# A change to a kernel

A Trainium2 kernel in Tile for eight cores. Each change is traced through the code before it is run; then its result is given, and at the end why.

## The inputs

From the reference program:

~~~python
D_MODEL = 2048
BATCH = 1
SEQ = 512
DEPTH = 1
CHUNK = 64
Q_BLOCK = 128
HEAD_DIM = 128
N_HEADS = 4
BRANCH_W = N_HEADS * HEAD_DIM
N_BRANCH = 3
LEFT_CHUNKS = 8
BAND = (LEFT_CHUNKS + 1) * CHUNK
MAX_REL = 128
N_REL = 2 * MAX_REL + 1
QKVG_COLS = N_BRANCH * 4 * BRANCH_W
IN_COLS = QKVG_COLS + N_HEADS + N_BRANCH * D_MODEL
EPS = 1e-6
NEG = -1e30
kernel_name = "hybrid_fox_chunkrel_stickbreak_gated"
_drawn_inputs = setup_float32
def setup_float32(seed: int = 0) -> dict:
    key = jax.random.key(0)
    ks = jax.random.split(key, 10)
    f32 = jnp.float32
    x = jax.random.normal(ks[0], (BATCH, SEQ, D_MODEL), f32)
    norm_g = 1.0 + 0.02 * jax.random.normal(ks[1], (DEPTH, D_MODEL), f32)
    w_in = jax.random.normal(ks[2], (DEPTH, D_MODEL, IN_COLS), f32) * D_MODEL ** -0.5
    b_f = 3.0 + 0.1 * jax.random.normal(ks[3], (DEPTH, N_HEADS), f32)
    b_gate = 0.02 * jax.random.normal(ks[4], (DEPTH, N_BRANCH * D_MODEL), f32)
    qk_norm_g = 1.0 + 0.02 * jax.random.normal(ks[5], (DEPTH, 4, HEAD_DIM), f32)
    rel_bias = 0.5 * jax.random.normal(ks[6], (DEPTH, N_HEADS, N_REL), f32)
    w_up = jax.random.normal(ks[7], (DEPTH, N_BRANCH, BRANCH_W, D_MODEL), f32) * BRANCH_W ** -0.5
    w_out = jax.random.normal(ks[8], (DEPTH, D_MODEL, D_MODEL), f32) * D_MODEL ** -0.5
    return {"x": x, "norm_g": norm_g, "w_in": w_in, "b_f": b_f, "b_gate": b_gate,
            "qk_norm_g": qk_norm_g, "rel_bias": rel_bias, "w_up": w_up, "w_out": w_out}
def setup_float32(seed=0):
    import zlib
    import numpy as np
    out = dict(_drawn_inputs(seed))
    spreads = {}
    factors = {'norm_g': 7.098, 'b_f': 22.229, 'b_gate': 8.0, 'qk_norm_g': 8.0, 'rel_bias': 3.167}
    for name, (base, spread) in spreads.items():
        noise = np.random.default_rng([zlib.crc32(name.encode()), seed]).standard_normal(out[name].shape)
        drawn = base * np.exp(spread * noise) if base else spread * noise
        out[name] = __import__('jax').numpy.asarray(drawn.astype(out[name].dtype))
    for name, factor in factors.items():
        out[name] = (out[name] * factor).astype(out[name].dtype)
    return out
def setup_inputs():
    return {k: jnp.asarray(v).astype(jnp.bfloat16) for k, v in setup_float32(0).items()}
~~~

## The kernel

This version passes the check below.

~~~python
import numpy as np
import concourse.bass as bass
from concourse import mybir
from concourse.libnrt import (
    PhysicalAddress,
    get_dma_mask_from_physical,
    logical_to_physical_core_id,
)
from concourse.kernels.custom_comms.operand import DstId, remote_transfer
F32 = mybir.dt.float32
BF = mybir.dt.bfloat16
HF = mybir.dt.float16
ACT = mybir.ActivationFunctionType
OP = mybir.AluOpType
NEG = -1e30
G8 = [list(range(8))]
EPS = 1e-6
RS = 128.0 ** -0.25
def input_shard_spec():
    q = ("core_b", "hbm")
    return {
        "b_f": (None, q),
        "rel_bias": (None, q, None),
        "w_up": (None, None, None, q),
        "w_out": (None, None, q),
    }
def _phys(arm, rank):
    base = arm.logical - arm.logical % 8
    return logical_to_physical_core_id(base + rank, arm.node_id_4, trn_type="TRN2")
def _engines(mask, taken, n):
    free = [e for e in range(16) if (mask & ~taken) >> e & 1][:n]
    assert len(free) == n, (hex(mask), hex(taken), n)
    return sum(1 << e for e in free)
def transmit(tc, cc, parts):
    for arm in tc.SwitchCoreId([mybir.EngineType.Pool], n=256):
        me = arm.logical % 8
        for recv, (plan, n_in, dst_all) in zip(cc.sems, parts):
            transfers, taken = [], 0
            for t, src, dst, per in plan(me):
                pd = _phys(arm, t)
                m = _engines(get_dma_mask_from_physical(arm.pa.phys, pd), taken, per)
                taken |= m
                pa = PhysicalAddress.from_phys(pd)
                transfers.append(
                    remote_transfer(
                        dst_ids=[DstId(rid=pa.rid, pnc=pa.pnc)],
                        dma_engine_mask=m,
                        remote_sem=recv.sem,
                        src=src,
                        dst=dst,
                    )
                )
            cc.remote_dma_fused(transfers)
        for recv, (plan, n_in, dst_all) in zip(cc.sems, parts):
            if n_in(me):
                cc.wait_inc(recv, n_in(me), acquire=[dst_all], expected_ns=3000)
def collective(tc, name, dsts):
    return tc.collective(replica_groups=G8, shared_outs=dsts, sems=len(dsts), stream=name)
def send(tc, name, *parts):
    with collective(tc, name, [p[2] for p in parts]) as cc:
        transmit(tc, cc, parts)
def kernel(tc, ins, outs):
    nc = tc.nc
    x, w_in = ins["x"], ins["w_in"]
    out = outs[0]
    table = np.array([[NEG, 0.0], [0.0, 1.0]], np.float32)
    etab = nc.inline_tensor(table)
    text = nc.dram_tensor("text_ext", [1, 512], BF)
    with (
        tc.sbuf_pool(name="c", bufs=1) as cp,
        tc.sbuf_pool(name="s", bufs=2) as sp,
        tc.sbuf_pool(name="w", bufs=3) as wp,
        tc.psum_pool(name="mm", bufs=3) as pm,
        tc.psum_pool(name="lg", bufs=2) as plg,
        tc.psum_pool(name="tr", bufs=2) as ptr,
        tc.psum_pool(name="sm", bufs=1) as psm,
    ):
        zero = cp.tile([128, 512], BF, name="zero")
        nc.vector.memset(zero[:], 0.0)
        def eye(dt, name, anti=False):
            t = cp.tile([128, 128], dt, name=name)
            nc.gpsimd.memset(t[:], 0.0)
            nc.gpsimd.affine_select(
                out=t[:], in_=t[:], compare_op=OP.not_equal, fill=1.0,
                base=-127 if anti else 0, pattern=[[1 if anti else -1, 128]], channel_multiplier=1,
            )
            return t
        mhalf = cp.tile([128, 4], F32, name="mhalf")
        nc.vector.memset(mhalf[:], -0.5)
        idh, idb = eye(HF, "idh"), eye(BF, "idb")
        wv = w_in[0].rearrange("(k p) c -> p k c", p=128)
        wf = cp.tile([128, 16, 4], BF, name="wf")
        nc.scalar.dma_start(out=wf[:], in_=wv[:, :, 6144:6148], allow_slow_non_contiguous=True)
        rows = cp.tile([16, 2, 128], BF, name="rows")
        nc.scalar.dma_start(out=rows[:, 0, :], in_=ins["norm_g"][0].rearrange("(k p) -> k p", p=128))
        nc.scalar.preload_act_table_set("natural_log_exp_and_others")
        pid = nc.sync.partition_id()
        he = nc.sync.snap(pid // 4)
        bulk = []
        def load(depth, **kw):
            d = nc.sync.dma_start(**kw)
            if len(bulk) >= depth:
                tc.add_manual_dep(
                    d.ins, bulk[-depth].ins.name,
                    mybir.DependencyInfo(mybir.DependencyClass.Sync, mybir.DependencyReason.DATA),
                    reason="bound the bytes queued on the DMA engines",
                )
            bulk.append(d)
        xt = cp.tile([128, 2, 2048], BF, name="xt")
        xv = x[0].rearrange("(e b p) c -> p e b c", p=128, b=2)
        for b, c, w in ((0, 0, 1024), (0, 1024, 1024), (1, 0, 2048)):
            load(9, out=xt[:, b, c:c + w], in_=xv[:, bass.ds(he, 1), b, c:c + w].rearrange("p e c -> p (e c)"))
        hp = nc.sync.snap(pid % 4)
        rel = [hp] + [nc.sync.snap((hp + i) % 4) for i in (1, 2, 3)]
        oth = nc.sync.snap(1 - he)
        cN = nc.sync.snap(oth * 512 + hp * 128)
        cP = nc.sync.snap(he * 512 + hp * 128 + 1024)
        def snap(eng):
            r = eng.partition_id()
            e = eng.snap(r // 4)
            return e, eng.snap(1 - e), r
        _, ho_a, pa = snap(nc.scalar)
        hp_a = nc.scalar.snap(pa % 4)
        wq = {}
        order = (2, 0, 1)
        wg = {}
        def load_gate(n, depth, a=0, w=512, step=4):
            if a == 0:
                wg[n] = cp.tile([128, 16, 512], BF, name=f"wg{n}", tag=f"wg{n}")
            for k in range(0, 16, step):
                load(depth, out=wg[n][:, k:k + step, a:a + w],
                     in_=wv[:, k:k + step, bass.ds(hp * 512 + (6148 + n * 2048 + a), w)])
        bfb = cp.tile([128, 1], BF, name="bfb")
        nc.gpsimd.dma_start(out=bfb[:], in_=ins["b_f"][:, :].broadcast_to([128, 1]))
        tcb = cp.tile([128, 1], BF, name="tcb")
        rb = ins["rel_bias"]
        nc.gpsimd.dma_start(out=tcb[:], in_=rb[0, :, 256:257].broadcast_to([128, 1]))
        nc.gpsimd.dma_start(out=text[:, 0:257], in_=rb[0, :, :])
        nc.gpsimd.dma_start(out=text[:, 257:512].rearrange("a b -> b a"), in_=rb[0, :, 256:257].broadcast_to([255, 1]))
        load_gate(2, 5)
        nc.sync.dma_start(
            out=rows[0:2, 1, :],
            in_=ins["qk_norm_g"][0].rearrange("(i o) p -> o i p", o=2)[bass.ds(oth, 1)].rearrange("o i p -> (o i) p"),
        )
        gb = cp.tile([4, 3, 128], BF, name="gb")
        nc.sync.dma_start(
            out=gb[:],
            in_=ins["b_gate"][0].rearrange("(n q t p) -> q t n p", n=3, q=4, p=128)[bass.ds(hp, 1)]
            .rearrange("q t n p -> (q t) n p"),
        )
        em = cp.tile([128, 2], F32, name="em")
        nc.sync.dma_start(out=em[:], in_=etab[bass.ds(he, 1), :].broadcast_to([128, 2]))
        load_gate(0, 9, 0, 384, 8)
        for n in order:
            wq[n] = wp.tile([128, 16, 257], BF, name=f"wq{n}", tag="w")
            if n == 2:
                nc.scalar.copy(wq[2][:, :, 256:257], wf[:, :, bass.ds(hp_a, 1)])
            for k in range(0, 16, 4):
                for j, c in enumerate((cN, cP)):
                    load(7 if n == 2 else 5 if n != 1 else 3, out=wq[n][:, k:k + 4, j * 128:(j + 1) * 128], in_=wv[:, k:k + 4, bass.ds(c + n * 2048, 128)])
        hank = cp.tile([128, 256], BF, name="hank")
        nc.sync.dma_start(out=hank[:], in_=bass.AP(text, 1, [[1, 128], [1, 256]]))
        load_gate(0, 2, 384, 128)
        load_gate(1, 2)
        tri = cp.tile([128, 128], BF, name="tri")
        dA = cp.tile([128, 128], F32, name="dA")
        ss = cp.tile([128, 2, 3], F32, name="ss")
        rr = cp.tile([128, 2], F32, name="rr")
        dg = cp.tile([128, 2, 128], HF, name="dg")
        jk = cp.tile([128, 2, 2048], BF, name="jk")
        hn = [[cp.tile([128, 8, 256], HF, name=f"hn{h}{i}") for i in range(2)] for h in range(2)]
        cols = cp.tile([128, 16], F32, name="cols")
        def stats(b):
            r = rr[:, b:b + 1]
            cuts = (0, 768, 1408) if b else (0, 1024, 1408)
            for i in range(2):
                nc.scalar.activation(jk[:, 0, cuts[i]:cuts[i + 1]], xt[:, b, cuts[i]:cuts[i + 1]], ACT.Square,
                                     accum_out=ss[:, b, i:i + 1])
            last = xt[:, b, cuts[2]:2048]
            nc.vector.tensor_tensor_reduce(jk[:, 1, cuts[2]:2048], last, last, 1.0, 2048 * EPS, OP.mult, OP.add,
                                           ss[:, b, 2:3])
            nc.gpsimd.tensor_scalar(r, ss[:, b, 0:1], ss[:, b, 1:2], ss[:, b, 2:3], OP.add, OP.add)
            nc.gpsimd.tensor_tensor(r, r, mhalf[:, 0:1], OP.pow)
        def diag(b):
            nc.vector.tensor_scalar(dg[:, b, :], idh[:], rr[:, b:b + 1], 2048.0 ** 0.5, OP.mult, OP.mult)
        def flip(i, b, k, on_act):
            pt = (ptr if i % 2 else plg).tile([128, 4, 128], F32, name="tr" if i % 2 else "lg")
            for j in range(4):
                nc.tensor.matmul(pt[:, j, :], xt[:, b, (k + j) * 128:(k + j + 1) * 128], dg[:, b, :],
                                 start=True, stop=True, skip_group_check=True)
            dst = hn[1][k // 8][:, k % 8:k % 8 + 4, b * 128:(b + 1) * 128]
            if on_act:
                for j in range(4):
                    nc.scalar.activation(dst[:, j, :], pt[:, j, :], ACT.Copy, scale=cols[:, k + j:k + j + 1])
            else:
                step = 2 if b == 0 and k == 0 else 4
                for j in range(0, 4, step):
                    nc.vector.tensor_tensor(dst[:, j:j + step, :], pt[:, j:j + step, :],
                                            cols[:, k + j:k + j + step].unsqueeze(2).broadcast_to([128, step, 128]), OP.mult)
        qsc = cp.tile([128, 2], F32, name="qsc")
        hb = cp.tile([128, 12], F32, name="hb")
        bB = [cp.tile([128, 512], BF, name=f"bB{q}") for q in range(2)]
        kv = [cp.tile([128, 2, 2, 512], HF, name=f"kv{n}") for n in range(3)]
        def slot(n, e, h, a, b):
            return kv[n][:, bass.ds(e, 1), h, a:b].rearrange("p e c -> p (e c)")
        th = cp.tile([128, 3, 2, 4, 128], HF, name="th")
        pg = {}
        def gate_mm(n, dt, k, a=0, w=256):
            key = (n, dt) if (n, dt) == (0, 3) else (n, dt // 2)
            if key not in pg:
                pg[key] = pm.tile([128, 512], F32, name="mm")
            d = dt % 2
            nc.tensor.matmul(pg[key][:, d * 256 + a:d * 256 + a + w], wg[n][:, k, dt * 128:(dt + 1) * 128],
                             hn[1][k // 8][:, k % 8, a:a + w], start=(k == 0 and a == 0 and (d == 0 or n == 0 and dt == 3)),
                             stop=(k == 15 and (d == 1 or n == 0 and dt == 2)), skip_group_check=True)
        def gate_out(n, dt):
            d = dt % 2
            nc.scalar.activation(th[:, n, :, dt, :], pg[(n, dt) if (n, dt) == (0, 3) else (n, dt // 2)][:, d * 256:d * 256 + 256].rearrange("p (b s) -> p b s", b=2),
                                 ACT.Tanh, bias=hb[:, n * 4 + dt:n * 4 + dt + 1], scale=0.5)
        def gate_units(n):
            def unit(p, k):
                def run():
                    for kk in (k, k + 1):
                        gate_mm(n, p, kk)
                    if k == 14 and p:
                        if p == 1:
                            gate_out(n, 0)
                        gate_out(n, p)
                return run
            return [unit(p, k) for p in range(4) for k in range(0, 16, 2)]
        def gate_units_tb(n, tb):
            def unit(dt, k):
                def run():
                    d = dt % 2
                    if d == 0 and k == 0:
                        pg[n, tb, dt // 2] = (plg if dt or tb else pm).tile([128, 2, 128], F32, name="lg" if dt or tb else "mm")
                    pt = pg[n, tb, dt // 2]
                    for kk in range(k, k + 4):
                        nc.tensor.matmul(pt[:, d, :], wg[n][:, kk, dt * 128:(dt + 1) * 128],
                                         hn[1][kk // 8][:, kk % 8, tb * 128:tb * 128 + 128], start=(d == 0 and kk == 0),
                                         stop=(d == 1 and kk == 15), skip_group_check=True)
                    if k == 12 and d:
                        for e in range(2):
                            nc.scalar.activation(th[:, n, tb, dt - 1 + e, :], pt[:, e, :], ACT.Tanh,
                                                 bias=hb[:, n * 4 + dt - 1 + e:n * 4 + dt + e], scale=0.5)
                return run
            return [unit(dt, k) for dt in range(4) for k in range(0, 16, 4)]
        pp = {}
        s4 = cp.tile([128, 2, 4], F32, name="s4")
        qk = {}
        ff = cp.tile([128, 4], F32, name="ff")
        def units_c():
            n = 2
            def unit(h, k):
                def run():
                    if k == 0:
                        pp[n, h, 0] = (pm if h else plg).tile([128, 256], F32, name="mm" if h else "lg")
                        pp[n, h] = (plg if h else psm).tile([128, 2, 129], F32, name="lg" if h else "sm")
                    pa, pb = pp[n, h, 0], pp[n, h]
                    nc.tensor.matmul(pa[:], wq[n][:, k, 0:128], hn[h][k // 8][:, k % 8, :],
                                     start=(k == 0), stop=(k == 15), skip_group_check=True)
                    for b in range(2):
                        nc.tensor.matmul(pb[:, b, :], hn[h][k // 8][:, k % 8, b * 128:(b + 1) * 128],
                                         wq[n][:, k, 128:257], start=(k == 0 and b == 0), stop=(k == 15 and b == 1),
                                         skip_group_check=True)
                    if k == 15:
                        nc.vector.tensor_scalar(kv[n][:, 0, h, 0:256], pa[:], RS, None, OP.mult)
                        nc.scalar.copy(kv[n][:, 0, h, 256:512].bitcast(BF).rearrange("p (b d) -> p b d", b=2), pb[:, :, 0:128])
                        if h == 0:
                            exchange(n)
                        nc.vector.tensor_scalar(ff[:, 2 * h:2 * h + 2], pb[:, :, 128], bff[:], None, OP.add)
                return run
            return [unit(h, k) for h in (1, 0) for k in range(16)]
        def units_ab(n):
            def unit(h, k):
                def run():
                    if k == 0:
                        pp[n, h] = pm.tile([128, 512], F32, name="mm")
                    ps = pp[n, h]
                    for b in range(2):
                        nc.tensor.matmul(ps[:, b * 256:b * 256 + 256], hn[h][k // 8][:, k % 8, b * 128:(b + 1) * 128],
                                         wq[n][:, k, 0:256], start=(k == 0 and b == 0), stop=(k == 15 and b == 1),
                                         skip_group_check=True)
                    if k == 15:
                        pv = ps[:].rearrange("p (b c d) -> p b c d", b=2, c=2)
                        sl = s4[:, n, 2 * h:2 * h + 2]
                        jq = sp.tile([128, 2, 128], BF, name="jq")
                        nc.scalar.activation(jq[:, 0], pv[:, 0, 0, :], ACT.Square, accum_out=sl[:, 0:1])
                        nc.scalar.activation(jq[:, 1], pv[:, 1, 0, :], ACT.Square, accum_out=sl[:, 1:2])
                        nc.gpsimd.tensor_scalar(sl, sl, 1.0 / 128, EPS, OP.mult, OP.add)
                        nc.gpsimd.tensor_tensor(sl, sl, mhalf[:, 0:2], OP.pow)
                        nc.scalar.copy(kv[n][:, 0, h, 256:512].bitcast(BF).rearrange("p (b d) -> p b d", b=2), pv[:, :, 1, :])
                return run
            return [unit(h, k) for h in range(2) for k in range(16)]
        def scale_qk(n, h):
            pv = pp[n, h][:].rearrange("p (b c d) -> p b c d", b=2, c=2)
            qk[n, h] = sp.tile([128, 2, 128], HF, name="qk")
            nc.vector.tensor_tensor(qk[n, h][:], pv[:, :, 0, :],
                                    s4[:, n, 2 * h:2 * h + 2].unsqueeze(2).broadcast_to([128, 2, 128]), OP.mult)
        def flip_qk(n, h):
            pt = ptr.tile([128, 2, 128], HF, name="tr")
            for b in range(2):
                nc.tensor.transpose(pt[:, b, :], qk[n, h][:, b, :], idh[:])
            nc.vector.tensor_scalar(kv[n][:, 0, h, 0:256], pt[:].rearrange("p b s -> p (b s)"), qsc[:, n:n + 1], None, OP.mult)
            if h:
                exchange(n)
        def exchange(n):
            own, got = kv[n][:, 0], kv[n][:, 1]
            def plan(me):
                if me < 4:
                    return [(me + 4, own[:, 1], got[:, 0], 4), (me + 4, own[:, 0], got[:, 1], 4)]
                return [(me - 4, own[:, 0], got[:, 1], 8)]
            send(tc, f"kv{n}", (plan, lambda me: 8, got))
        sp4 = cp.tile([128, 4], F32, name="sp4")
        bA = [cp.tile([128, 512], F32, name=f"bA{q}") for q in range(2)]
        bff = cp.tile([128, 1], F32, name="bff")
        spl = cp.tile([128, 3, 4], BF, name="spl")
        def forget():
            fa = sp.tile([128, 4], F32, name="fa")
            nc.scalar.activation(fa[:], ff[:], ACT.Abs)
            nc.scalar.activation(fa[:], fa[:], ACT.Exp, scale=-1.0)
            nc.scalar.activation(fa[:], fa[:], ACT.Ln, bias=1.0)
            nc.vector.tensor_scalar(ff[:], ff[:], -1.0, 0.0, OP.mult, OP.max)
            nc.vector.tensor_tensor(sp4[:], ff[:], fa[:], OP.add)
            for i in range(3):
                nc.vector.tensor_copy(spl[:, i, :], sp4[:])
                if i < 2:
                    nc.vector.tensor_tensor(sp4[:], sp4[:], spl[:, i, :], OP.subtract)
        def forget_bias():
            pc = plg.tile([128, 4, 128], F32, name="lg")
            for b in range(4):
                for i in range(3):
                    nc.tensor.matmul(pc[:, b, :], spl[:, i, b:b + 1].broadcast_to([128, 128]), tri[:],
                                     start=(b == 0 and i == 0), stop=(b == 3 and i == 2), skip_group_check=True)
            tt = sp.tile([128, 4], F32, name="tt")
            nc.vector.tensor_copy(tt[:], pc[:, :, 127])
            nc.vector.tensor_scalar(bA[0][:, 128:256], pc[:, 1, :], tt[:, 1:2], em[:, 0:1], OP.subtract, OP.add)
            nc.vector.tensor_tensor(bA[0][:, 256:384], pc[:, 2, :], dA[:], OP.add)
            nc.vector.tensor_tensor(tt[:, 0:1], tt[:, 0:1], tt[:, 1:2], OP.add)
            nc.vector.tensor_copy(bA[1][:, 256:384], pc[:, 2, :])
            nc.vector.tensor_scalar(bA[0][:, 0:128], pc[:, 0, :], tt[:, 0:1], em[:, 0:1], OP.subtract, OP.add)
            nc.vector.scalar_tensor_tensor(bA[1][:, 384:512], pc[:, 3, :], tt[:, 2:3], dA[:], OP.add, OP.add)
            nc.gpsimd.tensor_copy(bA[1][:, 0:256], bA[0][:, 0:256])
        ysT = [cp.tile([128, 4, 256], BF, name=f"ysT{n}") for n in range(3)]
        Pt, PTt, po, sct, yq = {}, {}, {}, {}, {}
        def logits(n, q):
            nk = 384 + 128 * q
            lg = plg.tile([128, 512], F32, name="lg")
            for h, w in ((0, 256), (1, nk - 256)):
                nc.tensor.matmul(lg[:, 256 * h:256 * h + w], slot(n, ho_t, 1, q * 128, q * 128 + 128),
                                 slot(n, he_t, h, 0, w), start=True, stop=True, skip_group_check=True)
            P = Pt[n, q] = sp.tile([128, 512], HF, name="P")
            z = sp.tile([128, 512], F32, name="z")
            if n == 2:
                t = sp.tile([128, 512], F32, name="t")
                R = sp.tile([128, 516], F32, name="R")
                nc.gpsimd.memset(R[:, nk:nk + 1], 1.0)
                nc.scalar.activation(z[:, 0:nk], lg[:, 0:nk], ACT.Sigmoid)
                nc.vector.tensor_tensor(z[:, 0:nk], z[:, 0:nk], iC[q][:, 0:nk], OP.mult)
                nc.vector.tensor_scalar(t[:, 0:nk], z[:, 0:nk], -1.0, 1.0, OP.mult, OP.add)
                nc.vector.tensor_tensor_scan(R[:, 0:nk][:, ::-1], t[:, 0:nk][:, ::-1], zero[:, 0:nk], 1.0, OP.mult, OP.add)
                nc.vector.tensor_tensor(P[:, 0:nk], z[:, 0:nk], R[:, 1:nk + 1], OP.mult)
            else:
                b = bA if n == 0 else bB
                mx = sp.tile([128, 1], F32, name="mx")
                sm = sp.tile([128, 1], F32, name="smt")
                sct[n, q] = sm
                nc.vector.tensor_tensor_reduce(z[:, 0:nk], lg[:, 0:nk], b[q][:, 0:nk], 1.0, -3e38, OP.add, OP.max, mx[:])
                nc.vector.tensor_scalar(mx[:], mx[:], -1.0, None, OP.mult)
                nc.scalar.activation(P[:, 0:nk], z[:, 0:nk], ACT.Exp, bias=mx[:], accum_out=sm[:])
        def flip_p(n, q):
            nb = 3 + q
            pt = ptr.tile([128, 4, 128], HF, name="tr")
            for j in range(nb):
                nc.tensor.transpose(pt[:, j, :], Pt[n, q][:, j * 128:(j + 1) * 128], idh[:])
            PTt[n, q] = sp.tile([128, 4, 128], HF, name="PT")
            nc.scalar.copy(PTt[n, q][:, 0:nb, :], pt[:, 0:nb, :])
        def values(n, q):
            nb = 3 + q
            if q == 0:
                po[n] = psm.tile([128, 2, 128], F32, name="sm")
                yq[n] = sp.tile([128, 2, 128], BF, name="yq")
            o = po[n][:, q, :]
            for j in range(nb):
                c = 256 + j % 2 * 128
                nc.tensor.matmul(o, PTt[n, q][:, j, :], slot(n, he_t, j // 2, c, c + 128).bitcast(BF),
                                 start=(j == 0), stop=(j == nb - 1), skip_group_check=True)
            tg = sp.tile([128, 128], F32, name="tg")
            c = 256 + q * 128
            nc.scalar.activation(tg[:], slot(n, ho_a, 1, c, c + 128).bitcast(BF), ACT.Tanh, scale=0.5)
            nc.vector.scalar_tensor_tensor(tg[:], tg[:], 1.0, slot(n, ho_v, 1, c, c + 128).bitcast(BF), OP.add, OP.mult)
            if n != 2:
                nc.vector.reciprocal(sct[n, q][:], sct[n, q][:])
            if n == 2:
                nc.vector.tensor_tensor(yq[n][:, q, :], o, tg[:], OP.mult)
            else:
                nc.vector.scalar_tensor_tensor(yq[n][:, q, :], o, sct[n, q][:], tg[:], OP.mult, OP.mult)
        def group(me):
            return [me // 4 * 4 + (me + i) % 4 for i in (1, 2, 3)]
        def branch_out(n):
            pt = ptr.tile([128, 2, 128], BF, name="tr")
            for q in range(2):
                nc.tensor.transpose(pt[:, q, :], yq[n][:, q, :], idb[:])
            nc.vector.tensor_copy(ysT[n][:, 0, :], pt[:].rearrange("p b s -> p (b s)"))
            send(tc, f"ys{n}", (lambda me: [(t, ysT[n][:, 0], ysT[n][:, (me - t) % 4], 5) for t in group(me)],
                               lambda me: 15, ysT[n][:, 1:4]))
        ENG = mybir.EngineType
        warm = pm.tile([128, 512], F32, name="mm")
        def heat(n):
            for _ in range(n):
                nc.tensor.matmul(warm[:], zero[:, 0:128], zero[:], start=True, stop=True)
        def small_constants():
            pt = ptr.tile([128, 16], BF, name="tr")
            nc.tensor.transpose(pt[:, 0:2], rows[0:2, 1, :], idb[0:2, 0:2])
            for n in range(3):
                nc.tensor.transpose(pt[:, 2 + 4 * n:6 + 4 * n], gb[:, n, :], idb[0:4, 0:4])
            nc.vector.tensor_scalar(qsc[:], pt[:, 0:2], RS, None, OP.mult)
            nc.vector.tensor_scalar(hb[:], pt[:, 2:14], 0.5, None, OP.mult)
        rcv = [cp.tile([128, 8, 256], BF, name=f"rcv{j}") for j in range(4)]
        uc = units_c()
        g0 = gate_units(0)
        with tc.manual_schedule(engines={ENG.Activation, ENG.DVE, ENG.PE, ENG.Pool}):
            with collective(tc, "hn", [t[:] for t in hn[0]]) as cc:
                ho_v = snap(nc.vector)[1]
                heat(7)
                pt = ptr.tile([128, 16], BF, name="tr")
                nc.tensor.transpose(pt[:], rows[:, 0, :], idb[0:16, 0:16])
                nc.vector.tensor_copy(cols[:], pt[:])
                heat(11)
                he_t, ho_t, _ = snap(nc.tensor)
                stats(0)
                diag(0)
                stats(1)
                for i, (b, k, on_act) in enumerate(((0, 0, 0), (0, 4, 1), (0, 8, 0), (0, 12, 1))):
                    flip(i, b, k, on_act)
                diag(1)
                for k in range(4):
                    for dt in range(4):
                        gate_mm(2, dt, k, 0, 128)
                for i, (b, k, on_act) in enumerate(((1, 0, 0), (1, 4, 1), (1, 8, 0), (1, 12, 0))):
                    flip(i, b, k, on_act)
                ida = eye(BF, "ida", True)
                nc.gpsimd.memset(tri[:], 1.0)
                nc.gpsimd.affine_select(out=tri[:], in_=tri[:], compare_op=OP.is_ge, fill=0.0,
                                        base=0, pattern=[[1, 128]], channel_multiplier=-1)
                nc.gpsimd.memset(dA[:], 0.0)
                nc.gpsimd.affine_select(out=dA[:], in_=dA[:], compare_op=OP.is_ge, fill=NEG,
                                        base=0, pattern=[[-1, 128]], channel_multiplier=1)
                iC = [cp.tile([128, 512], BF, name=f"iC{q}") for q in range(2)]
                for q in range(2):
                    nc.gpsimd.memset(iC[q][:], 1.0)
                    nc.gpsimd.tensor_scalar(iC[q][:, 0:256], iC[q][:, 0:256], em[:, 1:2], None, OP.mult)
                    o = 256 + 128 * q
                    nc.gpsimd.affine_select(out=iC[q][:, o:o + 128], in_=iC[q][:, o:o + 128], compare_op=OP.is_gt, fill=0.0,
                                            base=0, pattern=[[-1, 128]], channel_multiplier=1)
                tcf = cp.tile([128, 1], F32, name="tcf")
                nc.gpsimd.tensor_tensor(tcf[:], tcb[:], em[:, 0:1], OP.add)
                nc.gpsimd.tensor_scalar(bB[0][:, 0:128], zero[:, 0:128], tcf[:], None, OP.add)
                nc.gpsimd.tensor_scalar(bB[1][:, 0:256], zero[:, 0:256], tcf[:], None, OP.add)
                nc.vector.tensor_copy(bff[:], bfb[:])
                for j in range(4):
                    nc.gpsimd.memset(rcv[j][:].rearrange("p r c -> p (r c)").bitcast(F32), 0.0)
                nc.gpsimd.tensor_copy(jk[0:1, 0, 0:1], wq[2][0:1, 4, 0:1])
                def half(i):
                    return lambda me: [((me + 4) % 8, hn[1][i][:], hn[0][i][:], 8)], lambda me: 8, hn[0][i][:]
                transmit(tc, cc, (half(0), half(1)))
        def rel_bias_tiles():
            pt = ptr.tile([128, 2, 128], BF, name="tr")
            for j in range(2):
                nc.tensor.transpose(pt[:, j, :], hank[:, j * 128:(j + 1) * 128], ida[:])
            toep = cp.tile([128, 2, 128], F32, name="toep")
            nc.vector.tensor_copy(toep[:], pt[:])
            nc.gpsimd.tensor_scalar(bB[0][:, 128:256], toep[:, 1, :], em[:, 0:1], None, OP.add)
            nc.gpsimd.tensor_copy(bB[1][:, 256:384], toep[:, 1, :])
            for q in range(2):
                o = 256 + 128 * q
                nc.gpsimd.tensor_copy(bB[q][:, o:o + 128], toep[:, 0, :])
                nc.gpsimd.memset(bB[q][0:64, o + 64:o + 128], NEG)
        wu = cp.tile([128, 4, 3, 512], BF, name="wu", tag="wg2")
        wuv = ins["w_up"][0].rearrange("n (h p) c -> p h n c", p=128)
        for i in range(4):
            load(2, out=wu[:, i], in_=wuv[:, bass.ds(rel[i], 1)].rearrange("p h n c -> p (h n) c"))
        wo = []
        xr = cp.tile([128, 2, 512], BF, name="xr")
        def load_wo():
            wo.extend(wp.tile([128, 2, 4, 512], BF, name=f"wo{i}", tag="w") for i in range(2))
            wov = ins["w_out"][0].rearrange("(r t p) c -> p r t c", p=128, r=4)
            for i in range(4):
                load(2, out=wo[i // 2][:, i % 2], in_=wov[:, bass.ds(rel[i], 1)].rearrange("p r t c -> p (r t) c"))
            nc.sync.dma_start(
                out=xr[:].rearrange("p b (e c) -> p e b c", e=1), in_=xv[:, bass.ds(he, 1), :, bass.ds(hp * 512, 512)]
            )
        mT = [cp.tile([128, 4, 4, 128], BF, name=f"mT{tb}") for tb in range(2)]
        acc = [cp.tile([128, 3, 512], F32, name=f"acc{tb}") for tb in range(2)]
        ob = [cp.tile([128, 256], BF, name=f"ob{j}") for j in range(4)]
        def up(tb, n, d0=0, nd=4):
            ps = pm.tile([128, 512], F32, name="mm")
            for d in range(nd):
                for i in range(4):
                    nc.tensor.matmul(ps[:, d * 128:(d + 1) * 128], wu[:, i, n, (d0 + d) * 128:(d0 + d + 1) * 128],
                                     ysT[n][:, i, tb * 128:(tb + 1) * 128], start=(i == 0), stop=(i == 3),
                                     skip_group_check=True)
            w = slice(d0 * 128, (d0 + nd) * 128)
            nc.vector.scalar_tensor_tensor(acc[tb][:, n, w], th[:, n, tb].rearrange("p d s -> p (d s)")[:, w], 1.0,
                                           ps[:, 0:nd * 128], OP.add, OP.mult)
            if n == 0:
                nc.vector.tensor_tensor(acc[tb][:, 0], acc[tb][:, 0], acc[tb][:, 2], OP.add)
            elif n == 1:
                nc.vector.tensor_tensor(mT[tb][:, 0].rearrange("p d s -> p (d s)")[:, w], acc[tb][:, 0, w],
                                        acc[tb][:, 1, w], OP.add)
        def merge(tb):
            for dh in range(2):
                up(tb, 1, 2 * dh, 2)
            send(tc, f"mg{tb}", (lambda me: [(t, mT[tb][:, 0], mT[tb][:, (me - t) % 4], 5) for t in group(me)],
                                lambda me: 15, mT[tb][:, 1:4]))
        def out_block(tb):
            pso = [pm.tile([128, 512], F32, name="mm") for _ in range(2)]
            for h, far in ((0, 0), (0, 1), (1, 0), (1, 1)) if tb else ((0, 0), (1, 0), (0, 1), (1, 1)):
                for i in ((1, 2, 3) if far else (0,)):
                    for dt in range(4):
                        nc.tensor.matmul(pso[h][:, 0:256], mT[tb][:, i, dt, :],
                                         wo[i // 2][:, i % 2, dt, h * 256:h * 256 + 256],
                                         start=(i == 0 and dt == 0), stop=(i == 3 and dt == 3))
                if far:
                    w = slice(256 * h, 256 * h + 256)
                    nc.vector.scalar_tensor_tensor(ob[2 * tb + h][:], pso[h][:, 0:256], 0.25, xr[:, tb, w], OP.mult, OP.add)
            def piece(j):
                def plan(me):
                    return [(0, ob[j][:], rcv[j][:, me], 8) if me else (0, ob[j][0:16, :], rcv[j][0:16, 0], 8)]
                return plan, lambda me: 0 if me else 64, rcv[j][:]
            send(tc, f"out{tb}", piece(2 * tb), piece(2 * tb + 1))
            dst = [out[0, e * 256 + tb * 128:e * 256 + (tb + 1) * 128, :].rearrange("p (r c) -> p r c", r=4)
                   for e in range(2)]
            for h in range(2):
                nc.sync.dma_start(out=dst[0][:, 0, 256 * h:256 * h + 256], in_=ob[2 * tb + h][:])
            for h in range(2):
                w, j = slice(256 * h, 256 * h + 256), 2 * tb + h
                nc.sync.dma_start(out=dst[0][:, 1:4, w], in_=rcv[j][:, 1:4, :])
                nc.scalar.dma_start(out=dst[1][:, :, w], in_=rcv[j][:, 4:8, :])
        with tc.manual_schedule(engines={ENG.PE, ENG.Activation, ENG.DVE}):
            for k, a in ((4, 0), (0, 128), (4, 128)):
                for kk in range(k, k + 4):
                    for dt in range(4):
                        gate_mm(2, dt, kk, a, 128)
            for k in range(8, 16):
                for dt in range(4):
                    gate_mm(2, dt, k)
            small_constants()
            for dt in range(4):
                gate_out(2, dt)
            for u in g0[:24] + uc:
                u()
            forget()
            nc.scalar.preload_act_table_set("sigmoid_and_others")
            plan = {
                "A": {14: [forget_bias], 18: [lambda: logits(2, 0)], 25: [lambda: scale_qk(0, 0)],
                      27: [lambda: logits(2, 1)]},
                "B": {0: [lambda: flip_p(2, 0)], 1: [lambda: scale_qk(0, 1), lambda: flip_qk(0, 0)], 5: [lambda: values(2, 0)],
                      10: [lambda: flip_qk(0, 1)], 12: [lambda: flip_p(2, 1)], 14: [rel_bias_tiles], 16: [lambda: values(2, 1)],
                      22: [lambda: scale_qk(1, 0)], 23: [lambda: branch_out(2)], 26: [lambda: flip_qk(1, 0), lambda: nc.scalar.preload_act_table_set("exp_and_others")],
                      28: [lambda: logits(0, 0)], 29: [lambda: logits(0, 1)]},
                "g0": {2: [lambda: flip_p(0, 0)], 4: [lambda: scale_qk(1, 1)], 5: [lambda: flip_p(0, 1)],
                       7: [lambda: values(0, 0)]},
                "g1": {0: [load_wo], 2: [lambda: flip_qk(1, 1)], 4: [lambda: values(0, 1)], 7: [lambda: branch_out(0)],
                       8: [lambda: logits(1, 0)], 10: [lambda: logits(1, 1)]},
                "up": {0: [lambda: flip_p(1, 0)], 1: [lambda: flip_p(1, 1)], 2: [lambda: values(1, 0)]},
                "h1": {0: [lambda: values(1, 1)], 2: [lambda: branch_out(1)]},
            }
            ups = [lambda tb=tb, n=n: up(tb, n) for n in (2, 0) for tb in range(2)]
            g1 = gate_units_tb(1, 1)
            for name, units in (("A", units_ab(0)), ("B", units_ab(1)), ("g0", g0[24:]), ("g1", gate_units_tb(1, 0)),
                                ("up", ups), ("h1", g1[:8] + [lambda: merge(0)] + g1[8:])):
                for i, u in enumerate(units):
                    for f in plan[name].get(i, ()):
                        f()
                    u()
            merge(1)
            out_block(0)
            out_block(1)
~~~

## The check

Each version is built for the chip and then run in the instruction-level simulator with its race detector on. The run must end, and the outputs must be finite and agree with the reference within bounds. A version can fail by a data race, a semaphore race, a deadlock, NaN or inf, wrong values, a read of memory that it has not written, or a refusal by the build. The simulator fills memory that was never written with NaN and refuses most reads of bytes that still belong to an earlier tile. Tile gives a tile its slot at its first write; tiles of one tag take their slots in the order in which the code first writes them, while other ready work may be reordered; a deadlock over slots is found when the kernel is built. The race detector takes semaphore waits and drains, with what follows from them, as order. Queue order serves between TensorE's matmuls and transposes, except in the row-tile case below; on another engine it does not order a compute instruction's write after an earlier compute instruction's read, whatever the distance. It also counts as data races, when nothing orders them, two engines on one PSUM bank and 32-partition quadrant, reads included; two matmuls from different row tiles of one tiling mode into one bank and quadrant; and two Pool instructions in which different Q7 cores both read or both write the same 16 partitions, the cores being counted from each operand's start partition. A wait on an engine's compute instruction covers its earlier compute instructions. Most reads of SBUF or PSUM bytes last written under another tensor's name are refused, padding included.

## Change 1, to the kernel above

~~~diff
--- before.py
+++ after.py
@@ -363,7 +363,7 @@
             else:
                 b = bA if n == 0 else bB
                 mx = sp.tile([128, 1], F32, name="mx")
-                sm = sp.tile([128, 1], F32, name="smt")
+                sm = sp.tile([128, 1], F32, name=f"smt{n}{q}")
                 sct[n, q] = sm
                 nc.vector.tensor_tensor_reduce(z[:, 0:nk], lg[:, 0:nk], b[q][:, 0:nk], 1.0, -3e38, OP.add, OP.max, mx[:])
                 nc.vector.tensor_scalar(mx[:], mx[:], -1.0, None, OP.mult)
@@ -374,7 +374,7 @@
             for j in range(nb):
                 nc.tensor.transpose(pt[:, j, :], Pt[n, q][:, j * 128:(j + 1) * 128], idh[:])
             PTt[n, q] = sp.tile([128, 4, 128], HF, name="PT")
-            nc.scalar.copy(PTt[n, q][:, 0:nb, :], pt[:, 0:nb, :])
+            (nc.vector.tensor_copy if n == 1 else nc.scalar.copy)(PTt[n, q][:, 0:nb, :], pt[:, 0:nb, :])
         def values(n, q):
             nb = 3 + q
             if q == 0:
@@ -401,7 +401,7 @@
             pt = ptr.tile([128, 2, 128], BF, name="tr")
             for q in range(2):
                 nc.tensor.transpose(pt[:, q, :], yq[n][:, q, :], idb[:])
-            nc.vector.tensor_copy(ysT[n][:, 0, :], pt[:].rearrange("p b s -> p (b s)"))
+            (nc.scalar.copy if n == 1 else nc.vector.tensor_copy)(ysT[n][:, 0, :], pt[:].rearrange("p b s -> p (b s)"))
             send(tc, f"ys{n}", (lambda me: [(t, ysT[n][:, 0], ysT[n][:, (me - t) % 4], 5) for t in group(me)],
                                lambda me: 15, ysT[n][:, 1:4]))
         ENG = mybir.EngineType
@@ -504,7 +504,7 @@
             nc.vector.scalar_tensor_tensor(acc[tb][:, n, w], th[:, n, tb].rearrange("p d s -> p (d s)")[:, w], 1.0,
                                            ps[:, 0:nd * 128], OP.add, OP.mult)
             if n == 0:
-                nc.vector.tensor_tensor(acc[tb][:, 0], acc[tb][:, 0], acc[tb][:, 2], OP.add)
+                nc.vector.tensor_tensor(acc[tb][:, 0, w], acc[tb][:, 0, w], acc[tb][:, 2, w], OP.add)
             elif n == 1:
                 nc.vector.tensor_tensor(mT[tb][:, 0].rearrange("p d s -> p (d s)")[:, w], acc[tb][:, 0, w],
                                         acc[tb][:, 1, w], OP.add)
@@ -558,18 +558,18 @@
                 "B": {0: [lambda: flip_p(2, 0)], 1: [lambda: scale_qk(0, 1), lambda: flip_qk(0, 0)], 5: [lambda: values(2, 0)],
                       10: [lambda: flip_qk(0, 1)], 12: [lambda: flip_p(2, 1)], 14: [rel_bias_tiles], 16: [lambda: values(2, 1)],
                       22: [lambda: scale_qk(1, 0)], 23: [lambda: branch_out(2)], 26: [lambda: flip_qk(1, 0), lambda: nc.scalar.preload_act_table_set("exp_and_others")],
-                      28: [lambda: logits(0, 0)], 29: [lambda: logits(0, 1)]},
-                "g0": {2: [lambda: flip_p(0, 0)], 4: [lambda: scale_qk(1, 1)], 5: [lambda: flip_p(0, 1)],
-                       7: [lambda: values(0, 0)]},
-                "g1": {0: [load_wo], 2: [lambda: flip_qk(1, 1)], 4: [lambda: values(0, 1)], 7: [lambda: branch_out(0)],
-                       8: [lambda: logits(1, 0)], 10: [lambda: logits(1, 1)]},
-                "up": {0: [lambda: flip_p(1, 0)], 1: [lambda: flip_p(1, 1)], 2: [lambda: values(1, 0)]},
-                "h1": {0: [lambda: values(1, 1)], 2: [lambda: branch_out(1)]},
+                      28: [lambda: logits(0, 0)]},
+                "g0": {0: [lambda: logits(0, 1)], 1: [lambda: scale_qk(1, 1)], 4: [lambda: flip_p(0, 0)]},
+                "g1": {0: [load_wo, lambda: flip_qk(1, 1)], 2: [lambda: flip_p(0, 1)], 3: [lambda: values(0, 0)],
+                       5: [lambda: values(0, 1)], 8: [lambda: branch_out(0)], 9: [lambda: logits(1, 0)],
+                       11: [lambda: logits(1, 1)], 14: [lambda: flip_p(1, 0)]},
+                "up": {1: [lambda: flip_p(1, 1), lambda: values(1, 0)], 2: [lambda: values(1, 1)], 4: [lambda: branch_out(1)]},
+                "h1": {},
             }
-            ups = [lambda tb=tb, n=n: up(tb, n) for n in (2, 0) for tb in range(2)]
+            ups = [lambda tb=tb, n=n, d=d: up(tb, n, d, 2) for n in (2, 0) for tb in range(2) for d in (0, 2)]
             g1 = gate_units_tb(1, 1)
             for name, units in (("A", units_ab(0)), ("B", units_ab(1)), ("g0", g0[24:]), ("g1", gate_units_tb(1, 0)),
-                                ("up", ups), ("h1", g1[:8] + [lambda: merge(0)] + g1[8:])):
+                                ("up", ups), ("h1", g1[:4] + [lambda: merge(0)] + g1[4:])):
                 for i, u in enumerate(units):
                     for f in plan[name].get(i, ()):
                         f()
~~~

### Trace

1. Hunks in order.
   - `logits`: tag `smt` (two slots) becomes four tags `smt00`, `smt01`, `smt10`, `smt11` in `sp`.
   - `flip_p`: for n=1 the copy of `pt` (tag `tr`) to `PT` moves from ScalarE to VectorE.
   - `branch_out`: for n=1 the copy of `pt` to `ysT[1][:, 0]` moves from VectorE to ScalarE.
   - `up`: for n=0 the sum over `acc` takes the slice `w`.
   - Plan: `logits(0,1)`, `scale_qk(1,1)`, `flip_qk(1,1)`, the n=0 and n=1 `flip_p`/`values`, both `branch_out`s and the n=1 `logits` move. `ups` becomes eight half units, and `merge(0)` moves from after `g1[:8]` to after `g1[:4]`. Tags touched include `lg`, `mm`, `tr`, `sm`, `P`, `PT`, `z`, `yq`, `qk`.

2. `smt`. Each tile is `[128, 1]` F32, written by `accum_out=sm[:]`, inverted in place by `nc.vector.reciprocal(sct[n, q][:], ...)` and read in the final multiply. `sct[n, q] = sm` keeps the handle, so writer and reader share a name. The growth is six further tiny slots, a few hundred bytes at most. The large tiles sum to roughly 207,000 bytes a partition (wg 49,152; w 24,672; hn and rcv 16,384 each; kv and acc 12,288 each; the rest smaller), against about 212,992 usable, so the tags fit.

3. Are the swapped copies legal? `flip_p(1,q)` reads HF in PSUM and writes HF in SBUF on VectorE. `branch_out(1)` reads BF PSUM on ScalarE and writes BF SBUF. The Trainium skill's PSUM page allows reads of any dtype at element alignment from both engines, and neither instruction writes PSUM. Copy is a filler function present in every activation table set. Both are legal.

4. `up` in halves. With `d0=0, nd=2`, `w` is 0:256 and `ps[:, 0:256]` is filled; with `d0=2`, `w` is 256:512. Each `d` group starts with `start=(i == 0)`, which clears the bank's bits while earlier groups are already complete, so no sum is lost. `ups` runs n=2: tb0 d0, tb0 d2, tb1 d0, tb1 d2, then n=0 likewise. Would an unsliced sum add twice? `nc.vector.tensor_tensor(acc[tb][:, 0, w], acc[tb][:, 0, w], acc[tb][:, 2, w], OP.add)` restricts each sum to its own half, and both n=2 halves precede it. Each half is added once, and nothing unwritten is read.

5. `kv1` chain. `pp[1,1]` completes at B31. `scale_qk(1,1)` now comes before g0 unit 1, and `flip_qk(1,1)` before g1 unit 0. `qk` has two slots: `qk[1,1]` takes the one of `qk[0,1]`, whose transposes ran at B10. The exchange for n=1 is still issued after `ys2` and before `ys0`, the same on every core. `logits(1,0)` at g1 9 follows it.

6. `P`, `PT`, `z`, `sm`, `yq`. First writes of `P`: (0,0) at B28, (0,1) at g0 0, (1,0) at g1 9, (1,1) at g1 11. Their readers `flip_p(0,0)` at g0 4 and `flip_p(0,1)` at g1 2 both precede the reuse. `PT`: (0,0) at g0 4, (0,1) at g1 2, (1,0) at g1 14; `values(0,0)` at g1 3 and `values(0,1)` at g1 5 precede that last write. `sm` has one slot: `po[0]` opens at g1 3 and its last reader is at g1 5; `po[1]` opens at up 1. `yq[1]` reuses the slot of `yq[2]`, done at B23. `z` is consumed inside each `logits`. All reuse points back in queue order.

7. `lg`, two slots, is the sensitive tag. `logits(0,0)` and `logits(0,1)` release on VectorE's `tensor_tensor_reduce`. g1 is `gate_units_tb(1, 0)`: units 0 to 7 use `mm`; unit 8 (dt=2, k=0) opens an `lg` tile, call its slot X, held until the Tanh of unit 15. `logits(1,0)` then comes before unit 9 and takes Y. `logits(1,1)` comes before unit 11 and is a third tile while X is still open. Formerly the order was `logits(1,0)`, unit 8, `logits(1,1)`.
   Question: can PE, in order, stall at `logits(1,1)` for X, whose release depends on units 11 to 15 behind it? If slots strictly rotated, yes: a deadlock. The language's description has slots allocated from a free pool, given at first write. Y becomes free once `nc.vector.tensor_tensor_reduce(z[:, 0:nk], lg[:, 0:nk], ...)` of `logits(1,0)` is done, and nothing in that reduce depends on later PE work. So `logits(1,1)` takes Y and PE proceeds. This rests on free-pool allocation.

8. h1. `g1[:4]` is tb=1, dt=0, k=0..12: it opens an `lg` tile, left open across `merge(0)`. `merge(0)` uses only `mm` through `up(0, 1, ...)`, three slots, each released by VectorE. Its inputs: `th[:, 1, 0]` from g1 units 7 and 15; `acc[0][:, 0]` from ups 4 and 5; `ysT[1]` from `branch_out(1)`, now before up 4. The receive waits only on peers that reach the same `branch_out(1)`. Then units 4 to 7 close the tile and unit 8 takes the other slot. PE merely stalls at `merge(0)`.

9. `mm` and `tr`. `pg[0,3]` opens at g0 0 and closes at g0 7; g1 unit 0 opens one tile, closed at unit 7; the eight `ups` each hold one briefly. `tr` tiles run `flip_qk(1,1)`, `flip_p(0,1)`, `branch_out(0)`, `flip_p(1,0)`, `flip_p(1,1)`, `branch_out(1)`, each drained by a copy placed directly after it. No tile stays open across two others.

10. Bank sharing in `po[1]`: `values(1,1)` writes `o[:, 1]` with `start` while VectorE may read `o[:, 0]`. They lie in one tile of one bank, and Tile serialises two engines on the same bank within a tensor. The q=0 group is finished, so the cleared bits cost nothing.

11. ACT tables. `exp_and_others` is preloaded at B26; the moved Exp and Tanh calls come later and lie in that set.

12. Weighing. Values, names, dtypes and table sets all close. The riskiest new access is the third `lg` tile at g1 11, closed by the reduce of `logits(1,0)` freeing Y under free-pool allocation; strict rotation would make it a build-time deadlock. The forecast is a pass, with that deadlock as the main remaining risk.

Verdict before the run: it passes the check (chance of passing: 79 in 100).

### Result

The version passed the check.

## Why change 1 passed

A near version deadlocked:

~~~text
concourse.bass_interp.DeadlockException: Deadlock detected!
Tile smt_4101 (needed by I-4104, InstActivation from kernel.py::370) is waiting for a slot of tag 'smt' (without tag= or offset=, a tile's tag is its name) of pool 's' (bufs=2); all of that tag's slots are held by smt_3496, smt_3520.
If the tiles on a line above must be live at the same time, raise bufs= for their tag or give some of them another tag.
Core 0, ins I-4115, InstActivation from kernel.py::390 deadlocked waiting for instruction I-4104, InstActivation from kernel.py::370 to start in instruction I-4115
[cut]
~~~

From that version to this one (the hunks that bear on the fault; 2 others are left out):

~~~diff
--- before.py
+++ after.py
@@ -364,5 +364,5 @@
                 b = bA if n == 0 else bB
                 mx = sp.tile([128, 1], F32, name="mx")
-                sm = sp.tile([128, 1], F32, name="smt")
+                sm = sp.tile([128, 1], F32, name=f"smt{n}{q}")
                 sct[n, q] = sm
                 nc.vector.tensor_tensor_reduce(z[:, 0:nk], lg[:, 0:nk], b[q][:, 0:nk], 1.0, -3e38, OP.add, OP.max, mx[:])
@@ -559,13 +559,13 @@
                       10: [lambda: flip_qk(0, 1)], 12: [lambda: flip_p(2, 1)], 14: [rel_bias_tiles], 16: [lambda: values(2, 1)],
                       22: [lambda: scale_qk(1, 0)], 23: [lambda: branch_out(2)], 26: [lambda: flip_qk(1, 0), lambda: nc.scalar.preload_act_table_set("exp_and_others")],
-                      29: [lambda: logits(0, 0)]},
-                "g0": {0: [lambda: scale_qk(1, 1), lambda: logits(0, 1)], 3: [lambda: flip_p(0, 0)]},
-                "g1": {0: [load_wo], 1: [lambda: flip_qk(1, 1)], 2: [lambda: flip_p(0, 1)], 3: [lambda: logits(1, 0)],
-                       4: [lambda: values(0, 0)], 5: [lambda: logits(1, 1)], 6: [lambda: values(0, 1)],
-                       8: [lambda: flip_p(1, 0)], 9: [lambda: branch_out(0)], 11: [lambda: flip_p(1, 1)],
-                       12: [lambda: values(1, 0)], 15: [lambda: values(1, 1)]},
-                "up": {1: [lambda: branch_out(1)]}, "h1": {},
+                      28: [lambda: logits(0, 0)]},
+                "g0": {0: [lambda: logits(0, 1)], 1: [lambda: scale_qk(1, 1)], 4: [lambda: flip_p(0, 0)]},
+                "g1": {0: [load_wo, lambda: flip_qk(1, 1)], 2: [lambda: flip_p(0, 1)], 3: [lambda: values(0, 0)],
+                       5: [lambda: values(0, 1)], 8: [lambda: branch_out(0)], 9: [lambda: logits(1, 0)],
+                       11: [lambda: logits(1, 1)], 14: [lambda: flip_p(1, 0)]},
+                "up": {1: [lambda: flip_p(1, 1), lambda: values(1, 0)], 2: [lambda: values(1, 1)], 4: [lambda: branch_out(1)]},
+                "h1": {},
             }
-            ups = [lambda tb=tb, n=n: up(tb, n) for n in (2, 0) for tb in range(2)]
+            ups = [lambda tb=tb, n=n, d=d: up(tb, n, d, 2) for n in (2, 0) for tb in range(2) for d in (0, 2)]
             g1 = gate_units_tb(1, 1)
             for name, units in (("A", units_ab(0)), ("B", units_ab(1)), ("g0", g0[24:]), ("g1", gate_units_tb(1, 0)),
~~~

The place where this could most easily break is the `smt` slot. Each `sm` is written by ScalarE's `Exp` in `logits` and held until the last `scalar_tensor_tensor` of `values`, which also needs `tg` from a ScalarE `Tanh`. `manual_schedule` keeps ScalarE in code order.

The near version had `name="smt"` with two slots and called `logits(1, 0)` at g1 3, before `values(0, 0)` at g1 4. The third `sm` needed a slot held by the tiles of (0,0) and (0,1). Their release waits on a `Tanh` queued behind the stuck `Exp`. The message says so: I-4104 lacks a slot with both `smt` slots held, and I-4115, an activation, waits on I-4104 to start. Counted from the hunk that begins at line 364, line 370 is that `Exp` and line 390 is the `Tanh` of `values`.

The rule, from the message and the check: a tile's slot is taken at its first write, and under a fixed engine order a queue blocked on it cannot reach the work behind it that the freeing of the slot needs.

Here `name=f"smt{n}{q}"` gives each tile its own tag, so no `sm` waits on another. The plan is a second guard: `values(0, 0)` at 3 and `values(0, 1)` at 5 precede `logits(1, 0)` at 9. Either alone should break this cycle (not run separately). In the kernel before change 1 the one shared tag was protected by that same order: `values(0, 1)` at g1 4, `logits(1, 0)` at g1 8.

On a chip. No chip run of this version is shown, and a pass in the simulator leaves that open.

The trace in hindsight. The forecast was right. Steps 6 and 7 decided it by ordering reuse and tracing the `lg` slots. Step 2 sees the four tags and correctly counts six further slots, but tests only names and space; no step asks whether a waiting `Exp` could block the `Tanh` that the release of a slot waits on. Step 6's printed order does place both n=0 `values` before g1 9.

Step 9 is false in "each drained by a copy placed directly after it": `flip_qk` drains its `tr` tile with `tensor_scalar(..., qsc[:, n:n + 1], None, OP.mult)`. Its list of `tr` tiles also leaves out `flip_p(0, 0)`, which change 1 moves to g0 4. Its conclusion stands.

Step 7 rested on free-pool allocation; the pass settles that doubt for Tile: the third `lg` tile caused no deadlock.

To carry over. When calls are reordered under a fixed engine order, list for each small tag its live tiles, and, where they hold all of its slots, check that for at least one of these slots the next first write does not sit, on its engine's queue, ahead of the instruction that frees it or of one that this instruction waits on.
